# A change to a kernel

A Trainium2 kernel in raw Bass. Each change is traced through the code before it is run; then its result is given, and at the end why.

## The inputs

From the reference program:

~~~python
D_MODEL = 1024
BATCH = 1
SEQ = 256
DEPTH = 1
D_INNER = D_MODEL
M_WIDTH = D_INNER // 2
M_HEADS = 4
M_HEAD_DIM = M_WIDTH // M_HEADS
H_WIDTH = D_INNER - M_WIDTH
H_GROUPS = 8
HYENA_ORDER = 2
N_DIR = 2
CHUNK = 128
FILTER_EMB = 33
FILTER_HIDDEN = 64
N_SIN = 3
DECAY_TARGET = 1e-2
FAST_DECAY_PCT = 0.3
SLOW_DECAY_PCT = 1.5
D_FF = 4 * D_MODEL
N_GATE = 2 * N_DIR * M_HEADS
EPS = 1e-6
OFF_MQ = 0
OFF_MK = OFF_MQ + M_WIDTH
OFF_HV = OFF_MK + M_WIDTH
OFF_HX1 = OFF_HV + H_WIDTH
OFF_HX2 = OFF_HX1 + H_WIDTH
N_CONV = OFF_HX2 + H_WIDTH
OFF_MV = N_CONV
OFF_MO = OFF_MV + M_WIDTH
OFF_GATE = OFF_MO + M_WIDTH
N_IN = OFF_GATE + N_GATE
MIX_WIDTH = D_MODEL
ATTN_WIDTH = MIX_WIDTH // 2
POOL_WIDTH = MIX_WIDTH - ATTN_WIDTH
N_HEADS = 8
HEAD_DIM = ATTN_WIDTH // N_HEADS
DILATED_BRANCHES = ((128, 1), (512, 4), (2048, 16))
MAX_SPAN = 2048
Q_BLOCK = 128
POOL_WINDOWS = (2, 4, 8, 16)
POOL_GROUP = POOL_WIDTH // len(POOL_WINDOWS)
PEER_HEADS = 8
PEER_NKEYS = 128
N_MOD = 6
def setup_inputs(seed=0):
    out = dict(first_inputs(seed))
    for name, value in second_inputs(seed + 1).items():
        if name != "x":
            out[name + "_2"] = value
    return out
def setup_inputs(seed=0):
    import zlib
    import numpy as np
    out = dict(_drawn_inputs(seed))
    spreads = {}
    factors = {'b_ada_2': 7.25, 'norm1_g_2': 7.321, 'pool_scale_2': 5.168, 'norm2_g_2': 4.818}
    for name, (base, spread) in spreads.items():
        noise = np.random.default_rng([zlib.crc32(name.encode()), seed]).standard_normal(out[name].shape)
        drawn = base * np.exp(spread * noise) if base else spread * noise
        out[name] = __import__('jax').numpy.asarray(drawn.astype(out[name].dtype))
    for name, factor in factors.items():
        out[name] = (out[name] * factor).astype(out[name].dtype)
    return out
~~~

## The kernel

This version passes the check below. Parts that the changes do not touch are left out, as marked.

~~~python
import math
from contextlib import ExitStack
import numpy as np
import concourse.bass as bass
import concourse.mybir as mybir
P = 128
T = 256
TT = T // P
D = 1024
DC = D // P
FF = 4 * D
HALF = 512
HC = HALF // P
M_HEADS = 4
FILTER_EMB, FILTER_HIDDEN = 33, 64
A_HEADS, A_DIM = 8, 64
HEAD_ORDER = (0, 2, 4, 6, 1, 3, 5, 7)
BRANCHES = ((128, 1), (512, 4), (2048, 16))
WINDOWS = (2, 4, 8, 16)
PAD = 16
PEER_HEADS, NKEYS, TOPK = 8, 128, 16
SLOTS = PEER_HEADS * TOPK
GROUPS = 8
N_MOD = 6
EPS = 1e-6
NEG = -1e30
LOWEST = -3.0e38
BESIDE = 36
GROUP = 4
RING = 4
TILE = D
# ... lines 32 to 34 left out
ALU = mybir.AluOpType
ACT = mybir.ActivationFunctionType
AX = mybir.AxisListType
STREAM = {}
# ... lines 39 to 43 left out
N_TILES = _at
COLS = {}
# ... lines 46 to 52 left out
N_COLS = _at
CONST = {}
# ... lines 55 to 58 left out
N_CONST = _at
# ... lines 60 to 68 left out
COUNT_AT = A_HEADS * P + A_HEADS * T
ATT_COLS = COUNT_AT + HC * T
class Queue:
    def __init__(self, engine, sem):
        self.engine, self.sem, self.n, self.i, self.per = engine, sem, 32, None, 0
        engine.sem_inc(sem, self.n)
    def after(self, *steps):
        for sem, value in steps:
            self.engine.wait_ge(sem, value)
    def mark(self, instruction):
        instruction.then_inc(self.sem, 1)
        self.n += 1
        return (self.sem, self.n if self.i is None else self.n + self.i * self.per)
    def enter(self, i, per):
        self.i, self.per, self.first = i, per, self.n
    def again(self, i):
        self.i, self.n = i, self.first
    def leave(self, trips):
        assert self.n == self.first + self.per, (self.n - self.first, self.per)
        self.n = self.first + trips * self.per
        self.i = None
        return (self.sem, self.n)
    def before(self, nth):
        assert self.first + nth > self.per
        return (self.sem, self.i * self.per + (self.first + nth - self.per))
    def last(self):
        return (self.sem, self.n)
    def here(self, nth):
        return (self.sem, self.i * self.per + (self.first + nth))
    def last_at(self, back=0):
        return (self.sem, self.i * self.per + (self.n + back))
def build(nc, x_d, tiles_d, u_d, v_d, ada_d, cols_d, const_d, const1_d, att_d, gate_w_d, f1_d, f23_d, f4_d,
          fbias_d, poolw_d, keys_d, out_d):
    ctx = ExitStack()
    with ctx:
        def sem(name):
            return ctx.enter_context(nc.semaphore(name))
        def sb(name, shape, stack=ctx, dt=F32):
            return stack.enter_context(nc.sbuf_tensor(name, [P, *shape], dt))
        PE = Queue(nc.tensor, sem("pe_steps"))
        VE = Queue(nc.vector, sem("vector_steps"))
        SE = Queue(nc.scalar, sem("scalar_steps"))
        GP = Queue(nc.gpsimd, sem("gpsimd_steps"))
        banks = [ctx.enter_context(nc.psum_tensor(f"bank{n}", [P, 512], F32)) for n in range(8)]
        freed = {}
        def free(*numbers):
            PE.after(*(freed[b] for b in numbers if b in freed))
# ... lines 116 to 128 left out
        def col(name, c=0, n=1, rows=P):
            return cols[0:rows, COLS[name] + c:COLS[name] + c + n]
        def col_at(name, c):
            return cols[:, bass.ds(c + COLS[name], 1)]
        def cst(name, n, rows=P):
            return const[0:rows, CONST[name]:CONST[name] + n]
        ident, ones = cst("ident", P), cst("ones", P)
        iota = cst("iota", P)
        eps_col = cst("eps", 1)
        def load(engine, name, out, in_):
            s = sem("loaded_" + name)
            engine.dma_start(out, in_).then_inc(s, 16)
            return (s, 16)
        tables = [0]
        def load_table(function):
            n = tables[0]
            tables[0] += 1
            SE.mark(nc.scalar.activation(table_out[:, n:n + 1], eps_col, function))
# ... lines 147 to 149 left out
        def fetch(k, j, source):
            nc.sync.wait_ge(half_used, 2 * j + 2)
            nc.sync.dma_start(ring[:, k, :], source.rearrange("a p n -> p (a n)")).then_inc(tile_loaded[k], 16)
        def arrived(k, j):
            return (tile_loaded[k], (j - k) * (16 // RING) + 16)
        def used(j, half=1):
            return (half_used, j * 2 + (half + 1 + 2 * RING))
# ... lines 157 to 173 left out
        def parts_of(j, half):
            return (half_split, (j - whole[0]) * 2 + (half + 1))
        def add_parts(out, weight, moving, start, stop):
            nc.tensor.matmul(out, weight[0], moving[0], start=start, stop=False)
            nc.tensor.matmul(out, weight[0], moving[1], start=False, stop=False)
            return nc.tensor.matmul(out, weight[1], moving[0], start=False, stop=stop)
        def product3(out, k, j, rhs, first=True, last=True, inputs=None):
            for half in range(2):
                PE.after(parts_of(j, half), *(inputs[half:half + 1] if inputs else ()))
                for c in range(half * DC // 2, (half + 1) * DC // 2):
                    at = slice(c * P, (c + 1) * P)
                    mm = add_parts(out, (w_hi[:, k % 2, at], w_lo[:, k % 2, at]), rhs(c), first and c == 0,
                                   last and c == DC - 1)
                mm.then_inc(half_used, 1)
        def block(k, c):
            return ring[:, k, c * P:(c + 1) * P]
        def product(out, k, j, rhs, first=True, last=True):
            PE.after(arrived(k, j))
            for c in range(DC):
                mm = nc.tensor.matmul(out, block(k, c), rhs(c), start=first and c == 0, stop=last and c == DC - 1)
                if c % (DC // 2) == DC // 2 - 1:
                    mm.then_inc(half_used, 1)
        def h_parts(c):
            return h_hi[:, c, :], h_lo[:, c, :]
        def into_parts(src, at, ready):
            SE.after(*ready)
            s = SE.mark(nc.scalar.copy(h_hi[:, at:at + 2, :], src))
            VE.after(s)
            return VE.mark(nc.vector.tensor_tensor(h_lo[:, at:at + 2, :], src, h_hi[:, at:at + 2, :],
                                                   ALU.subtract))
# ... lines 204 to 236 left out
            def __init__(self, dst, squares):
                self.dst, self.squares, self.steps = dst, squares, 2 if squares else 1
                self.frees = [(SE, self.steps * (k + 1)) for k in range(RING)]
            def __call__(self, k, chunk, psum, done):
                SE.after(done)
                SE.mark(nc.scalar.copy(self.dst[:, bass.ds(chunk, 1), :], psum.unsqueeze(1)))
                if self.squares:
                    add_square(k, psum)
        def copied_layer(name, n, dst, squares=False, last=False, inputs=None):
            evict = Evict(dst, squares)
            queues = [(SE, evict.steps * RING)] + ([(GP, RING)] if squares else [])
            return linear(name, n, evict, queues, last=last, inputs=inputs)
        def values(name, v_sb, scale=None):
            base = STREAM[name]
            for k in range(RING):
# ... lines 252 to 270 left out
        def inverse_root(summed, bank, width=D):
            SE.after(summed)
            root = freed[bank] = SE.mark(nc.scalar.activation(rstd[:, :], banks[bank][:, 0:T], ACT.Sqrt,
                                                              bias=eps_col, scale=1.0 / width))
            VE.after(root)
            return VE.mark(nc.vector.reciprocal(rstd[:, :], rstd[:, :]))
        def inverse_rms(bank, ready):
            PE.after(ready)
            free(bank)
            return inverse_root(PE.mark(nc.tensor.matmul(banks[bank][:, 0:T], ones, sumsq[:, :], start=True,
                                                         stop=True)), bank)
        def add_square(k, chunk):
            SE.after(GP.before(k + 1))
            s = SE.mark(nc.scalar.activation(square[:, k, :], chunk, ACT.Square))
            GP.after(s, GP.last_at() if k else GP.before(GP.per))
            GP.mark(nc.gpsimd.tensor_tensor(sumsq[:, :], sumsq[:, :], square[:, k, :], ALU.add))
        def clear_sumsq():
            GP.after(GP.mark(nc.gpsimd.memset(sumsq[:, :], 0.0)))
        def chunk_square(src, c, bank, ready, square=square):
            SE.after(ready)
            if c >= RING:
                SE.after(squared[c - RING])
            else:
                squared.clear() if c == 0 else None
                free(bank)
            PE.after(SE.mark(nc.scalar.activation(square[:, c % RING, :], src[:, c, :], ACT.Square)))
            squared.append(PE.mark(nc.tensor.matmul(banks[bank][:, 0:T], ones, square[:, c % RING, :],
                                                    start=c == 0, stop=c == DC - 1)))
            return squared[-1]
        squared = []
        def part_chunk(src, c, gain, ready, shift=None):
            SE.after(ready)
            rounded = SE.mark(nc.scalar.activation(h_hi[:, c, :], src[:, c, :], ACT.Identity,
# ... lines 304 to 306 left out
            if shift is None:
                rest = nc.vector.scalar_tensor_tensor(h_lo[:, c, :], src[:, c, :], gain, h_hi[:, c, :], ALU.mult,
                                                      ALU.subtract)
            else:
                rest = nc.vector.scalar_tensor_tensor(h_lo[:, c, :], src[:, c, :], shift, h_hi[:, c, :], ALU.add,
                                                      ALU.subtract)
            return VE.mark(rest)
        def residual_chunk(y, c, gain):
            GP.after(VE.mark(nc.vector.scalar_tensor_tensor(y[:, c, :], y[:, c, :], gain, rstd[:, :], ALU.mult,
                                                            ALU.mult)))
            return GP.mark(nc.gpsimd.tensor_tensor(xT[:, c, :], xT[:, c, :], y[:, c, :], ALU.add))
        def adaptive_parts(tmp, normed, shift):
            VE.after(normed)
            steps = []
            for c in range(DC):
                s = VE.mark(nc.vector.scalar_tensor_tensor(tmp[:, c, :], xT[:, c, :], gain[:, c:c + 1], rstd[:, :],
                                                           ALU.mult, ALU.mult))
                if c:
                    steps.append(part_chunk(tmp, c - 1, None, products, modulation(shift, c - 1)))
                products = s
            steps.append(part_chunk(tmp, DC - 1, None, products, modulation(shift, DC - 1)))
            return [steps[DC // 2 - 1], steps[DC - 1]]
        def modulation(n, c):
            return mod[:, n * DC + c:n * DC + c + 1]
        def adaptive_gain(name, scale):
            return VE.mark(nc.vector.scalar_tensor_tensor(gain[:, :], mod[:, scale * DC:(scale + 1) * DC], 1.0,
                                                          col(name, 0, DC), ALU.add, ALU.mult))
        loaded_x = load(nc.sync, "x", xT[:, :, :], x_d)
# ... lines 335 to 340 left out
        with ExitStack() as one:
# ... lines 342 to 362 left out
            def c1v(name, n, rows=P):
                return c1[0:rows, CONST1[name]:CONST1[name] + n]
# ... lines 365 to 388 left out
            def filter_layer(n, lhsT, rhs, ready):
                H = FILTER_HIDDEN
                PE.after(*ready)
                free(5)
                mm = PE.mark(nc.tensor.matmul(banks[5][0:H, 0:T], lhsT, rhs, start=True, stop=True))
# ... lines 394 to 411 left out
            def input_gates():
                PE.after(whole_ready, loaded_gw)
                free(6)
                for c in range(DC):
                    mm = nc.tensor.matmul(banks[6][0:16, 0:T], gate_w[:, c, :], scratch[:, c, :], start=c == 0,
                                        stop=c == DC - 1)
                VE.after(PE.mark(mm))
                s = freed[6] = VE.mark(nc.vector.tensor_tensor(gates[0:16, :], banks[6][0:16, 0:T], rstd[0:16, :],
                                                               ALU.mult))
                SE.after(s)
                return SE.mark(nc.scalar.activation(gates[0:16, :], gates[0:16, :], ACT.Identity,
                                                    bias=col("b_gates", rows=16)))
            scaled = square
            def taps(k, at, ready):
                dst, z = cv_room[:, bass.ds(at, 1), :], scaled[:, k:k + 1, :]
                SE.after(ready)
                s = SE.mark(nc.scalar.activation(dst, z, ACT.Identity, bias=col_at("conv_b", at - 1),
                                                 scale=col_at("tap1", at - 1)))
                VE.after(s)
                right, left = dst[:, :, 1:T], dst[:, :, 0:T - 1]
                s = VE.mark(nc.vector.scalar_tensor_tensor(right, z[:, :, 0:T - 1], col_at("tap0", at - 1), right,
                                                           ALU.mult, ALU.add))
                VE.after(s)
                return VE.mark(nc.vector.scalar_tensor_tensor(left, z[:, :, 1:T], col_at("tap2", at - 1), left,
                                                              ALU.mult, ALU.add))
            class Conv:
                frees = [(VE, 3 * k + 1) for k in range(RING)]
                def __call__(self, k, chunk, psum, done):
                    VE.after(done, VE.before(3 * k + 6) if k < RING - 1 else VE.here(3))
                    VE.mark(nc.vector.tensor_tensor(scaled[:, k, :], psum, rstd[:, :], ALU.mult))
                    taps((k - 1) % RING, chunk, VE.here(3 * k - 2) if k else VE.before(3 * RING - 2))
            cleared = VE.mark(nc.vector.memset(scaled[:, RING - 1, :], 0.0))
            VE.after(cleared)
# ... lines 445 to 470 left out
            def row(name):
                return rows[name][0:M_HEADS, :, :]
# ... lines 473 to 484 left out
            def bank_row(b):
                return banks[b][0:M_HEADS, :].rearrange("p (d t) -> p d t", d=2)
            SE.after(gates_rows)
            s = SE.mark(nc.scalar.activation(row("row_a"), bank_row(5), ACT.Abs))
            SE.after(s)
            s = SE.mark(nc.scalar.activation(row("row_a"), row("row_a"), ACT.Exp, scale=-1.0))
            SE.after(s)
            s = SE.mark(nc.scalar.activation(row("row_a"), row("row_a"), ACT.Ln, bias=1.0))
            VE.after(s)
            s = VE.mark(nc.vector.scalar_tensor_tensor(row("lf"), bank_row(5), 0.0, row("row_a"), ALU.min,
                                                       ALU.subtract))
            freed[5] = s
            VE.after(s)
            scan_ones = ones[0:M_HEADS, 0:1].to_broadcast([M_HEADS, T])
            def along(name, d):
                return rows[name][0:M_HEADS, 0, :] if d == 0 else rows[name][0:M_HEADS, 1, ::-1]
            for d in range(2):
                s = VE.mark(nc.vector.tensor_tensor_scan(along("csum", d), scan_ones, along("lf", d), 0.0,
# ... lines 503 to 553 left out
            zx_ready = s
            def forward(z, ready):
                PE.after(ready)
                free(0, 1, 2, 3)
                done = []
                for f in range(TT):
                    at = slice(f * P, (f + 1) * P)
                    for b, mat in ((2 * f, fwd_cos), (2 * f + 1, fwd_sin)):
                        for t in range(TT):
                            mm = nc.tensor.matmul(banks[b][:, :], mat[:, t, at], z[:, t, :], start=t == 0,
                                                  stop=t == TT - 1)
                    done.append(PE.mark(mm))
                return done
# ... lines 567 to 575 left out
            def spectrum(dst, matrix, src, b):
                free(b)
                for t in range(TT):
                    mm = nc.tensor.matmul(banks[b][:, :], matrix(t), src(t), start=t == 0, stop=t == TT - 1)
                mm = PE.mark(mm)
                SE.after(mm)
                freed[b] = SE.mark(nc.scalar.copy(dst, banks[b][:, :]))
                return freed[b]
            def filter_spectra(o):
                for f in range(TT):
                    at = slice(f * P, (f + 1) * P)
                    spectrum(spec_r[o][:, f, :], lambda t: fwd_cos[:, t, at], lambda t: ks[:, o, t, :], 4)
                    m = (lambda t: fwd_sin_a[:, t, :]) if f == 0 else (lambda t: fwd_sin[:, t, at])
                    spectrum(spec_i[o][:, f, :], m, lambda t: kf[:, o, t, :], 5)
                spectra[o] = spectrum(spec_n[o][:, :], lambda t: fwd_cos_a[:, t, :], lambda t: ks[:, o, t, :], 6)
# ... lines 591 to 593 left out
            def multiply_spectra(order, done):
                VE.after(spectra[order])
                for f in range(TT):
                    re, im = banks[2 * f][:, :], banks[2 * f + 1][:, :]
                    k_r, k_i = spec_r[order][:, f, :], spec_i[order][:, f, :]
                    k_n = spec_n[order][:, :] if f == 0 else k_r
                    VE.after(done[f])
                    VE.mark(nc.vector.tensor_tensor(yr[:, f, :], re, k_r, ALU.mult))
# ... lines 602 to 618 left out
            def mlstm_head(h):
                scores, peaks, negms, gate = banks[4], banks[5], banks[6], banks[7]
                den = peaks
                PE.after(qk_ready, rows_ready)
# ... lines 623 to 630 left out
                split((h + 1) % RING, STREAM["ogate"] + h + 1)
                product3(gate[:, 0:T], h, STREAM["ogate"] + h, h_parts)
                VE.after(mm, ccol_ready)
                SE.after(mm)
                for t in range(TT):
# ... lines 636 to 638 left out
                    for d in range(2):
                        at = (d * TT + t) * M_HEADS + h
                        e = SE.mark(nc.scalar.activation(k_tok[:, t, d * T:(d + 1) * T],
                                                         k_tok[:, t, d * T:(d + 1) * T], ACT.Exp,
                                                         bias=ccol[:, at:at + 1]))
                    VE.after(e)
                    s = VE.mark(nc.vector.scalar_tensor_tensor(
                        k_tok[:, t, :].rearrange("p (d n) -> p d n", d=2),
                        scores[:, t * T:(t + 1) * T].unsqueeze(1).to_broadcast([P, 2, T]), float(P) ** -0.5,
                        k_tok[:, t, :].rearrange("p (d n) -> p d n", d=2), ALU.mult, ALU.mult))
                g = freed[6] = SE.mark(nc.scalar.activation(guard[:, :], negms[:, :], ACT.Exp))
                VE.after(used(STREAM["ogate"] + h))
                freed[7] = VE.mark(nc.vector.tensor_tensor(og[:, h, :], gate[:, 0:T], rstd[:, :], ALU.mult))
                PE.after(s)
                for t in range(TT):
# ... lines 654 to 692 left out
            group_root = {"head": rows["lf"][:, 0, :], "group": rows["row_a"][:, 0, :]}
            def add_group_squares(name, bank, src, c, sq, ready):
                SE.after(ready)
                PE.after(SE.mark(nc.scalar.activation(sq[:, c, :], src[:, c, :], ACT.Square)))
                sums = c1v(name + "_sums", HC * GROUPS)[:, c * GROUPS:(c + 1) * GROUPS]
                if c == 0:
                    free(bank)
                return PE.mark(nc.tensor.matmul(banks[bank][0:GROUPS, 0:T], sums, sq[:, c, :], start=c == 0,
                                                stop=c == HC - 1))
            def inverse_roots(name, bank, summed, n):
                SE.after(summed)
                root = group_root[name][0:GROUPS, :]
                freed[bank] = SE.mark(nc.scalar.activation(root, banks[bank][0:GROUPS, 0:T], ACT.Sqrt,
                                                           bias=eps_col[0:GROUPS, :], scale=1.0 / n))
                VE.after(freed[bank])
                return VE.mark(nc.vector.reciprocal(root, root))
            def group_normalise(name, src, dst_at, room, gain_name, ready):
                PE.after(ready)
                free(room, room + 1)
                steps = []
# ... lines 713 to 766 left out
        with ExitStack() as two:
# ... lines 768 to 770 left out
            NQ = N_MOD * D // (2 * RING)
# ... lines 772 to 781 left out
            def added(half, b):
                return VE.before(b + 1 if half else 2 * b + 2)
            def ada_load(half, i, b):
                q = RING * half + b
                for step in (begun, added(half, b)):
                    nc.sync.wait_ge(*step)
                nc.sync.dma_start(ada_w[b][:, :], ada_d[bass.ds(i, 1), :, q * NQ:(q + 1) * NQ]
                                  .rearrange("a p n -> p (a n)")).then_inc(ada_loaded[b], 16)
            def ada_add(half, i, b):
                VE.after(added(half, b))
                q = RING * half + b
                VE.after((ada_loaded[b], i * 16 + 16 + half * DC * 16))
                dst = acc[:, q * NQ:(q + 1) * NQ]
                VE.mark(nc.vector.scalar_tensor_tensor(dst, ada_w[b][:, :], sc[:, bass.ds(i, 1)], dst,
                                                       ALU.mult, ALU.add))
            relu = sb("relu", [RING, T], two)
            class Relu2:
                frees = [(VE, 2 * k + 1) for k in range(RING)]
                def __call__(self, k, chunk, psum, done):
                    VE.after(done, GP.before(2 * k + 2))
                    s = VE.mark(nc.vector.scalar_tensor_tensor(relu[:, k, :], psum, 0.0, rstd[:, :], ALU.max,
                                                               ALU.mult))
# ... lines 804 to 806 left out
                    SE.after(s)
                    rounded = SE.mark(nc.scalar.activation(ff_hi[:, bass.ds(chunk, 1), :], relu[:, k:k + 1, :],
                                                           ACT.Square))
                    GP.after(squared, rounded)
                    GP.mark(nc.gpsimd.tensor_tensor(ff_lo[:, bass.ds(chunk, 1), :], square[:, k:k + 1, :],
                                                    ff_hi[:, bass.ds(chunk, 1), :], ALU.subtract))
                    ada_add(0, VE.i, k)
            VE.after(normed)
# ... lines 815 to 821 left out
            with nc.Fori(0, DC) as i:
                SE.enter(i, 2)
                GP.enter(i, 1)
                VE.enter(i, RING)
                for k in range(RING):
                    fetch(k, base + i * RING + k, tiles_d[bass.ds(base + i * RING + k, 1)])
                    ada_load(1, i, k)
                PE.after(SE.before(SE.per))
                for k in range(RING):
                    j = base + i * RING + k
                    split((k + 1) % RING, j + 1)
                    product3(banks[4][:, 0:T], k, j, lambda c: (ff_hi[:, k * DC + c, :], ff_lo[:, k * DC + c, :]),
                             first=k == 0, last=k == RING - 1)
                    ada_add(1, i, k)
                SE.after(used(base + i * RING + RING - 1))
                SE.mark(nc.scalar.copy(yT[:, bass.ds(i, 1), :], banks[4][:, 0:T].unsqueeze(1)))
                add_square(0, banks[4][:, 0:T])
            y_ready = freed[4] = SE.leave(DC)
            summed = GP.leave(DC)
            acc_ready = VE.leave(DC)
            normed = inverse_rms(5, summed)
            PE.after(acc_ready)
# ... lines 844 to 859 left out
        with ExitStack() as three:
# ... lines 861 to 891 left out
            def scores(t, first_bank):
                S = (t + 1) * P
                per_bank = 512 // S
                at = A_HEADS * P * t
                bias = att[:, at:at + A_HEADS * S].rearrange("p (h s) -> p h s", h=A_HEADS)
                for n_bank in range(A_HEADS // per_bank):
                    b = first_bank + n_bank
# ... lines 899 to 907 left out
                    s = freed[b] = VE.mark(nc.vector.scalar_tensor_tensor(
                        probs[t][:, hs, :], banks[b][:, :].rearrange("p (h s) -> p h s", s=S), A_DIM ** -0.5,
                        bias[:, hs, :], ALU.mult, ALU.add))
                return s
            def exponentials(t, ready):
                p, st = probs[t], stats[t]
                VE.after(ready)
                VE.after(VE.mark(nc.vector.tensor_reduce(st[:, 0, :], p[:, :, :], AX.X, ALU.max)))
                s = VE.mark(nc.vector.tensor_scalar(st[:, 0, :], st[:, 0, :], -1.0, None, ALU.mult))
                SE.after(s)
                for h in range(A_HEADS):
                    s = SE.mark(nc.scalar.activation(p[:, h, :], p[:, h, :], ACT.Exp, bias=st[:, 0, h:h + 1],
                                                     accum_out=st[:, 1, h:h + 1]))
                return s
            def divide_by_sums(t, ready):
                p, st = probs[t], stats[t]
                VE.after(ready)
                VE.after(VE.mark(nc.vector.reciprocal(st[:, 2, :], st[:, 1, :])))
                return VE.mark(nc.vector.tensor_tensor(p[:, :, :], p[:, :, :], st[:, 2, :].unsqueeze(2)
                                                       .to_broadcast([P, A_HEADS, (t + 1) * P]), ALU.mult))
            def transpose_probs(t, room, ready):
                PE.after(ready)
                for k in range(t + 1):
                    for g in range(2):
# ... lines 932 to 940 left out
            out_banks = (6, 7)
            def attend(t, ready):
                PE.after(ready)
                for n, h in enumerate(HEAD_ORDER):
                    lo = A_DIM * (h % 2)
                    bank, at = banks[out_banks[h // 4]], (h // 2 % 2) * T + t * P
                    for k in range(t + 1):
                        mm = nc.tensor.matmul(bank[lo:lo + A_DIM, at:at + P],
                                              v_sb[:, k, h * A_DIM:(h + 1) * A_DIM], pT[t][:, k, n, :],
                                              start=k == 0, stop=k == t)
                return PE.mark(mm)
# ... lines 952 to 977 left out
                VE.after(s)
                mixed_ready = VE.mark(nc.vector.tensor_tensor(mixed[:, g, :], mixed[:, g, :],
                                                              up[:, g, PAD:PAD + T], ALU.subtract))
            PE.after(v_ready)
            free(*out_banks)
            attend(1, transposed)
            transposed = transpose_probs(0, (2, 3), normed)
            att_done = attend(0, transposed)
            load_table(ACT.Sqrt)
            PE.after(mixed_ready, loaded_poolw)
            for g in range(HC):
                free(g)
                pooled = PE.mark(nc.tensor.matmul(banks[g][:, 0:T], poolw[:, g, :], mixed[:, g, :], start=True,
                                                  stop=True))
                VE.after(pooled)
                pool_ready = freed[g] = VE.mark(nc.vector.tensor_scalar(mixT[:, HC + g, :], banks[g][:, 0:T],
                                                                        col("pool_scale", g), None, ALU.mult))
            SE.after(att_done)
            for n, b in enumerate(out_banks):
                s = freed[b] = SE.mark(nc.scalar.copy(mixT[:, 2 * n:2 * n + 2, :],
                                                      banks[b][:, :].rearrange("p (a n) -> p a n", a=2)))
                att_ready = into_parts(mixT[:, 2 * n:2 * n + 2, :], 2 * n, [s])
            for c in (HC, HC + 2):
                pool_ready = into_parts(mixT[:, c:c + 2, :], c, [pool_ready])
            h_ready = [att_ready, pool_ready]
            class AddGated:
                frees = [(VE, k + 1) for k in range(RING)]
                def __call__(self, k, chunk, psum, done):
                    VE.after(done)
                    dst = xT[:, bass.ds(chunk, 1), :]
                    s = VE.mark(nc.vector.scalar_tensor_tensor(dst, psum.unsqueeze(1),
                                                               mod[:, bass.ds(chunk + 2 * DC, 1)], dst,
                                                               ALU.mult, ALU.add))
                    SE.after(s)
                    add_square(k, dst[:, 0, :])
            clear_sumsq()
            x_ready, _, summed = linear("out2", DC, AddGated(), [(VE, RING), (SE, RING), (GP, RING)],
                                        inputs=h_ready)
            VE.after(x_ready, adaptive_gain("norm2", 4))
            h_ready = adaptive_parts(scratch, inverse_rms(5, summed), 3)
            SE.after(h_ready[1])
        before_peer.close()
        acts = sb("acts", [NKEYS, T])
        pq = acts[:, 0:2 * PEER_HEADS, :]
        keys = sb("keys", [2, P])
        slotT = sb("slotT", [4, T + GROUP])
        def view(at, a, b):
            return acts[:, at:at + DC, :].rearrange("p n t -> p (n t)").rearrange("p (a b) -> p a b", a=a)
        score, second = view(96, 2 * PEER_HEADS, NKEYS), view(104, 2 * PEER_HEADS, NKEYS)
        left = view(112, 2 * PEER_HEADS, NKEYS)
        h_whole = view(120, DC, T)
        GP.after(h_ready[1], SE.last(), PE.last())
        loaded_keys = load(nc.gpsimd, "keys", keys[:, :, :], keys_d)
        (pq_ready,) = copied_layer("peer_q", 2 * PEER_HEADS, pq, last=True, inputs=h_ready)
        PE.after(pq_ready, loaded_keys)
        with ExitStack() as four:
            cand, pairs = score, left
            top_v = sb("top_v", [2 * PEER_HEADS, TOPK], four)
            top_i = sb("top_i", [2 * PEER_HEADS, TOPK], four, U32)
            best2 = sb("best2", [TT, PEER_HEADS, TOPK], four)
            best_i = sb("best_i", [PEER_HEADS, TOPK], four, U32)
            pos_i = sb("pos_i", [PEER_HEADS, TOPK], four, U32)
            key_f = sb("key_f", [2 * PEER_HEADS, TOPK], four)
            pos_f = sb("pos_f", [2, PEER_HEADS, TOPK], four)
            peak = sb("best_peak", [PEER_HEADS], four)
            zsum = sb("zsum", [TT, PEER_HEADS], four)
            slot2 = sb("slot2", [TT, 3, SLOTS], four)
            VE.after(pq_ready)
            whole_ready = VE.mark(nc.vector.tensor_tensor(h_whole, h_hi[:, :, :], h_lo[:, :, :], ALU.add))
            free(*range(8))
            for t in range(TT):
                for g in range(4):
                    for n in range(4):
                        hp = 4 * g + n
                        mm = nc.tensor.matmul(banks[4 * t + g][:, n * P:(n + 1) * P], pq[:, hp, t * P:(t + 1) * P],
                                              keys[:, hp % 2, :], start=True, stop=True)
                scored = PE.mark(mm)
            SE.after(scored)
            for t, dst in ((0, score), (1, second)):
                for g in range(4):
                    s = freed[4 * t + g] = SE.mark(nc.scalar.copy(
                        dst[:, 4 * g:4 * g + 4, :], banks[4 * t + g][:, :].rearrange("p (h s) -> p h s", h=4)))
            scores_ready = s
            PE.after(scores_ready, whole_ready)
            def activate(first, n, in_parts):
                base = N_TILES + first
                with nc.Fori(0, n // RING) as i:
                    SE.enter(i, RING)
                    for k in range(RING):
                        fetch(k, base + i * RING + k, u_d[bass.ds(i * RING + first + k, 1)])
                    for k in range(RING):
                        j = base + i * RING + k
                        PE.after(SE.before(k + 1))
                        if in_parts:
                            split((k + 1) % RING, j + 1)
                            product3(banks[k][:, 0:T], k, j, h_parts)
                        else:
                            product(banks[k][:, 0:T], k, j, lambda c: h_whole[:, c, :])
                        SE.after(used(j))
                        SE.mark(nc.scalar.activation(acts[:, bass.ds(i * RING + first + k, 1), :],
                                                     banks[k][:, 0:T].unsqueeze(1), ACT.Gelu))
                return SE.leave(n // RING)
            load_table(ACT.Gelu)
            activate(0, BESIDE, False)
            whole[0] += BESIDE
            def top16(n, src, rest, values, indices, ready):
                VE.after(*ready)
                for r in range(n):
                    s = VE.mark(nc.vector.max(values(r, 0), src(r)))
# ... lines 1087 to 1097 left out
            def eight(a):
                return lambda r, half: a[:, r, 8 * half:8 * half + 8]
            for t in range(TT):
                src = score if t == 0 else second
                best_v, slot = best2[:, t, :, :], slot2[:, t, :, :]
                s = top16(2 * PEER_HEADS, lambda r: src[:, r, :], lambda r: left[:, r, :], eight(top_v),
# ... lines 1104 to 1106 left out
                cand4 = cand[:, :, :].rearrange("p r k -> p (r k)").rearrange("p (h a b) -> p h a b", a=TOPK, b=TOPK)
                first = v4[:, :, 0, :].unsqueeze(3).to_broadcast([P, PEER_HEADS, TOPK, TOPK])
                other = v4[:, :, 1, :].unsqueeze(2).to_broadcast([P, PEER_HEADS, TOPK, TOPK])
                s = VE.mark(nc.vector.tensor_tensor(cand4, first, other, ALU.add))
                kf_ready = VE.mark(nc.vector.tensor_copy(key_f[:, :, :], top_i[:, :, :]))
                cand_r = cand[:, :, :].rearrange("p r k -> p (r k)").rearrange("p (h n) -> p h n", h=PEER_HEADS)
# ... lines 1113 to 1115 left out
                VE.after(s)
                s = VE.mark(nc.vector.tensor_copy(peak[:, :].unsqueeze(2), best_v[:, :, 0:1]))
                VE.after(s)
                s = VE.mark(nc.vector.tensor_tensor(best_v, best_v,
                                                    peak[:, :].unsqueeze(2).to_broadcast([P, PEER_HEADS, TOPK]),
                                                    ALU.subtract))
                for c, (op, n) in enumerate(((ALU.logical_shift_right, 4), (ALU.bitwise_and, TOPK - 1))):
                    s = VE.mark(nc.vector.tensor_single_scalar(pos_i[:, :, :], best_i[:, :, :], n, op))
                    VE.after(s)
                    s = VE.mark(nc.vector.tensor_copy(pos_f[:, c, :, :], pos_i[:, :, :]))
                    VE.after(s)
                VE.after(kf_ready)
                k4 = key_f[:, :, :].rearrange("p (h c) k -> p h c k", c=2)
                pairs4 = left[:, :, :].rearrange("p r k -> p (r k)").rearrange("p (h a b) -> p h a b", a=TOPK,
                                                                              b=TOPK)
                count = iota[:, 0:TOPK].unsqueeze(1).unsqueeze(1).to_broadcast([P, PEER_HEADS, TOPK, TOPK])
                for c in range(2):
                    place = pos_f[:, c, :, :].unsqueeze(3).to_broadcast([P, PEER_HEADS, TOPK, TOPK])
                    table = k4[:, :, c, :].unsqueeze(2).to_broadcast([P, PEER_HEADS, TOPK, TOPK])
                    s = VE.mark(nc.vector.tensor_tensor(pairs4, place, count, ALU.is_equal))
                    VE.after(s)
                    s = VE.mark(nc.vector.tensor_tensor(pairs4, pairs4, table, ALU.mult))
                    VE.after(s)
                    s = VE.mark(nc.vector.tensor_reduce(
                        slot[:, 2 * c, :].rearrange("p (h k) -> p h k", h=PEER_HEADS), pairs4, AX.X, ALU.add))
                    VE.after(s)
            SE.after(s)
            flat = best2[:, :, :, :].rearrange("p t h k -> p (t h) k")
            s = SE.mark(nc.scalar.activation(flat, flat, ACT.Exp))
            VE.after(s)
            zs = zsum[:, :, :].rearrange("p t h -> p (t h)")
            s = VE.mark(nc.vector.tensor_reduce(zs, flat, AX.X, ALU.add))
            VE.after(s)
            s = VE.mark(nc.vector.reciprocal(zs, zs))
            VE.after(s)
            for t in range(TT):
                s = VE.mark(nc.vector.tensor_tensor(
                    slot2[:, t, 1, :].rearrange("p (h k) -> p h k", h=PEER_HEADS), best2[:, t, :, :],
                    zsum[:, t, :].unsqueeze(2).to_broadcast([P, PEER_HEADS, TOPK]), ALU.mult))
            load_table(ACT.Gelu)
            split(0, N_TILES + BESIDE)
            acts_ready = activate(BESIDE, NKEYS - BESIDE, True)
            PE.after(s)
            for t in range(TT):
                free(4 + t)
                for n in range(3):
                    mm = nc.tensor.transpose(banks[4 + t][:, n * P:(n + 1) * P], slot2[:, t, n, :], ident)
                mm = PE.mark(mm)
                VE.after(mm)
                slots_ready = freed[4 + t] = VE.mark(nc.vector.tensor_copy(
                    slotT[:, 0:3, t * P:(t + 1) * P], banks[4 + t][:, 0:3 * P].rearrange("p (n k) -> p n k", n=3)))
            VE.after(slots_ready)
            slots_ready = VE.mark(nc.vector.tensor_scalar(slotT[:, 3, 0:T], slotT[:, 1, 0:T], -1.0, None,
                                                          ALU.mult))
        BODY = 4
        five = ctx.enter_context(ExitStack())
        hot1 = [sb(f"hot1_{b}", [GROUP, NKEYS], five) for b in range(2)]
        hot2 = [sb(f"hot2_{b}", [GROUP, NKEYS], five) for b in range(BODY)]
        def against_keys(row, at):
            shape = [P, GROUP, NKEYS]
            return (iota.unsqueeze(1).to_broadcast(shape),
                    slotT[:, row, bass.ds(at, GROUP)].unsqueeze(2).to_broadcast(shape))
        def one_hot(b, at, *wait_for):
            VE.after(*wait_for)
            return VE.mark(nc.vector.tensor_tensor(hot1[b][:, :, :], *against_keys(0, at), ALU.is_equal))
        VE.after(VE.mark(nc.vector.memset(slotT[:, :, T:T + GROUP], 0.0)))
        GP.after(slots_ready)
        SE.after(slots_ready)
        VE.after(slots_ready, acts_ready)
        PE.after(acts_ready, one_hot(0, 0))
        free(*range(BODY))
        per = 2
        trips = T // (BODY * GROUP)
        with nc.Fori(0, trips) as i:
            PE.enter(i, BODY)
            VE.enter(i, BODY * per)
            GP.enter(i, BODY)
            SE.enter(i, 2 * BODY)
            for b in range(BODY):
                at = i * (BODY * GROUP) + b * GROUP
                made1 = VE.before(BODY * per - 1) if b == 0 else VE.last_at(-1)
                GP.after(PE.before(b + 1))
                diff = GP.mark(nc.gpsimd.tensor_tensor(hot2[b][:, :, :], *against_keys(2, at), ALU.subtract))
                SE.after(diff)
                SE.after(SE.mark(nc.scalar.activation(hot2[b][:, :, :], hot2[b][:, :, :], ACT.Square)))
                for n in range(GROUP):
                    made2 = nc.scalar.activation(hot2[b][:, n, :], hot2[b][:, n, :], ACT.Relu,
                                                 scale=slotT[:, 3, bass.ds(at + n, 1)],
                                                 bias=slotT[:, 1, bass.ds(at + n, 1)])
                made2 = SE.mark(made2)
                PE.after(made1, made2, VE.before((b + 1) * per))
                for n in range(GROUP):
                    mm = nc.tensor.matmul(banks[b][:, n * P:(n + 1) * P], hot2[b][:, n, :], hot1[b % 2][:, n, :],
                                          start=True, stop=True)
                ahead = PE.before(BODY) if b == 0 else PE.last_at()
                multiplied = PE.mark(mm)
                one_hot((b + 1) % 2, at + GROUP, ahead)
                VE.after(multiplied)
                dst = acts[:, :, bass.ds(at, GROUP)]
                VE.mark(nc.vector.tensor_tensor(dst, banks[b][:, :].rearrange("p (n e) -> p e n", n=GROUP), dst,
                                                ALU.mult))
        PE.leave(trips)
        gated = VE.leave(trips)
        GP.leave(trips)
        SE.leave(trips)
        PE.after(gated)
        zeros = cst("zeros", HALF)
        for b in range(4):
            nc.tensor.matmul(banks[b][:, :], zeros[:, 0:P], zeros, start=True, stop=False, skip_group_check=True)
        base = N_TILES + NKEYS
        five.close()
        g_hi, g_lo = sb("g_hi", [2, T], dt=F32R), sb("g_lo", [2, T], dt=F32R)
        def split_acts(k, n):
            src = acts[:, bass.ds(n, 1), :]
            b = slice(k % 2, k % 2 + 1)
            nc.scalar.copy(g_hi[:, b, :], src)
            return lambda: nc.vector.tensor_tensor(g_lo[:, b, :], src, g_hi[:, b, :], ALU.subtract)
        load_table(ACT.Sqrt)
        SE.after(gated)
        VE.after(SE.mark(nc.scalar.copy(g_hi[:, 0:1, :], acts[:, 0:1, :])))
        PE.after(VE.mark(nc.vector.tensor_tensor(g_lo[:, 0:1, :], acts[:, 0:1, :], g_hi[:, 0:1, :], ALU.subtract)))
        def add_experts(i, follow=True):
            for k in range(RING):
                fetch(k, base + i * RING + k, v_d[bass.ds(i * RING + k, 1)])
            for k in range(RING):
                j = base + i * RING + k
                if follow or k < RING - 1:
                    split((k + 1) % RING, j + 1, lambda: split_acts(k + 1, i * RING + k + 1))
                product_of_half_banks(k, j, (g_hi[:, k % 2, :], g_lo[:, k % 2, :]))
        def product_of_half_banks(k, j, gates):
            for half in range(2):
                PE.after(parts_of(j, half))
                for c in range(half * DC // 2, (half + 1) * DC // 2):
                    at = slice(c * P, (c + 1) * P)
                    out = banks[c // 2][:, (c % 2) * T:(c % 2 + 1) * T]
                    for w, g in ((w_hi, gates[0]), (w_hi, gates[1]), (w_lo, gates[0])):
                        mm = nc.tensor.matmul(out, w[:, k % 2, at], g, start=False, stop=False,
                                              skip_group_check=True)
                mm.then_inc(half_used, 1)
        with nc.Fori(0, NKEYS // RING - 1) as i:
            add_experts(i)
        add_experts(NKEYS // RING - 1, False)
        for b in range(4):
            mm = nc.tensor.matmul(banks[b][:, :], zeros[:, 0:P], zeros, start=False, stop=True,
                                  skip_group_check=True)
        y_done = PE.mark(mm)
        VE.after(y_done)
        for c in range(DC):
            x_ready = VE.mark(nc.vector.scalar_tensor_tensor(
                xT[:, c, :], banks[c // 2][:, (c % 2) * T:(c % 2 + 1) * T], mod[:, 5 * DC + c:5 * DC + c + 1],
                xT[:, c, :], ALU.mult, ALU.add))
            summed = chunk_square(xT, c, 4, x_ready, acts[:, 2 * DC:2 * DC + RING, :])
        VE.after(inverse_root(summed, 4))
        outT = acts[:, 0:DC, :]
        stored = sem("stored")
        for c in range(DC):
            out_ready = VE.mark(nc.vector.scalar_tensor_tensor(outT[:, c, :], xT[:, c, :], col("final", c),
                                                               rstd[:, :], ALU.mult, ALU.mult))
            if c % 2:
                nc.sync.wait_ge(*out_ready)
                nc.sync.dma_start(out_d[:, c - 1:c + 1, :], outT[:, c - 1:c + 1, :]).then_inc(stored, 16)
        nc.sync.wait_ge(stored, 16 * DC // 2)
def constants():
    def pack(table, n_cols, parts):
        out = np.zeros((P, n_cols), np.float32)
        for name, a in parts.items():
            a = np.asarray(a, np.float64).astype(np.float32)
            out[:a.shape[0], table[name]:table[name] + a.shape[1]] = a
        return out
# ... lines 1285 to 1292 left out
    head_sums = np.tile((np.arange(HC)[:, None] == np.arange(GROUPS) // 2).reshape(1, -1), (P, 1))
    const = pack(CONST, N_CONST, {
        "ident": np.eye(P), "ones": np.ones((P, P)),
        "iota": np.tile(lanes, (P, 1)), "eps": np.full((P, 1), EPS),
# ... lines 1297 to 1307 left out
    def by_tile(a):
        return a.reshape(TT, P, -1).transpose(1, 0, 2).reshape(P, -1)
# ... lines 1310 to 1332 left out
    for n in range(TT):
        S = (n + 1) * P
# ... lines 1335 to 1341 left out
    att.append(np.tile(counts.reshape(1, -1), (P, 1)))
    return const, const1, np.concatenate(att, axis=1).astype(np.float32)
def kernel(**inputs):
# ... lines 1345 to 1347 left out
    def by_chunk(w):
        return w.reshape(DC, P, -1, P).transpose(2, 1, 0, 3).reshape(-1, P, TILE)
    def by_rows(w):
        return w.reshape(RING, 2, P, HALF).transpose(0, 2, 1, 3).reshape(RING, P, TILE)
# ... lines 1352 to 1360 left out
    def put(name, v, rows=P):
        v = v.reshape(-1, rows).T
        cols[:rows, COLS[name]:COLS[name] + v.shape[1]] = v
# ... lines 1364 to 1376 left out
    arrays = {
        "x": a["x"][0].T.reshape(DC, P, T).transpose(1, 0, 2),
        "tiles": tiles,
        "experts_u": a["peer_u_2"][0].reshape(NKEYS, P, DC, P).transpose(0, 3, 2, 1).reshape(NKEYS, P, TILE),
        "experts_v": a["peer_v_2"][0].reshape(NKEYS, P, TILE),
        "w_ada": a["w_ada_2"][0].reshape(DC, P, N_MOD * D),
        "cols": cols, "const": const, "const1": const1, "att": att,
# ... lines 1384 to 1393 left out
    args = [nc.dram_tensor(k, v.shape, F32, kind="ExternalInput").ap() for k, v in arrays.items()]
    args.append(nc.dram_tensor("out", (P, DC, T), F32, kind="ExternalOutput").ap())
# ... lines 1396 to 1399 left out
~~~

## The check

Each version is built for the chip and then run in the instruction-level simulator with its race detector on. The run must end, and the outputs must be finite and agree with the reference within bounds. A version can fail by a data race, a semaphore race, a deadlock, NaN or inf, wrong values, a read of memory that it has not written, or a refusal by the build. The simulator fills memory that was never written with NaN and refuses most reads of bytes that still belong to an earlier tile.

## Change 1, to the kernel above

~~~diff
--- before.py
+++ after.py
@@ -1020,7 +1020,7 @@
         acts = sb("acts", [NKEYS, T])
         pq = acts[:, 0:2 * PEER_HEADS, :]
         keys = sb("keys", [2, P])
-        slotT = sb("slotT", [4, T + GROUP])
+        slotT = sb("slotT", [3, T + GROUP])
         def view(at, a, b):
             return acts[:, at:at + DC, :].rearrange("p n t -> p (n t)").rearrange("p (a b) -> p a b", a=a)
         score, second = view(96, 2 * PEER_HEADS, NKEYS), view(104, 2 * PEER_HEADS, NKEYS)
@@ -1164,9 +1164,6 @@
                 VE.after(mm)
                 slots_ready = freed[4 + t] = VE.mark(nc.vector.tensor_copy(
                     slotT[:, 0:3, t * P:(t + 1) * P], banks[4 + t][:, 0:3 * P].rearrange("p (n k) -> p n k", n=3)))
-            VE.after(slots_ready)
-            slots_ready = VE.mark(nc.vector.tensor_scalar(slotT[:, 3, 0:T], slotT[:, 1, 0:T], -1.0, None,
-                                                          ALU.mult))
         BODY = 4
         five = ctx.enter_context(ExitStack())
         hot1 = [sb(f"hot1_{b}", [GROUP, NKEYS], five) for b in range(2)]
@@ -1178,45 +1175,48 @@
         def one_hot(b, at, *wait_for):
             VE.after(*wait_for)
             return VE.mark(nc.vector.tensor_tensor(hot1[b][:, :, :], *against_keys(0, at), ALU.is_equal))
+        def gate_rows(queue, b, at, ready):
+            queue.after(ready)
+            gate = slotT[:, 1, bass.ds(at, GROUP)].unsqueeze(2).to_broadcast([P, GROUP, NKEYS])
+            return queue.mark(queue.engine.tensor_tensor(hot1[b][:, :, :], hot1[b][:, :, :], gate, ALU.mult))
         VE.after(VE.mark(nc.vector.memset(slotT[:, :, T:T + GROUP], 0.0)))
         GP.after(slots_ready)
-        SE.after(slots_ready)
         VE.after(slots_ready, acts_ready)
-        PE.after(acts_ready, one_hot(0, 0))
+        PE.after(acts_ready)
         free(*range(BODY))
-        per = 2
+        gate_rows(GP, 0, 0, one_hot(0, 0))
+        PRODUCTS, VE_PER, GP_PER = (3, 5, 8, 10), 10, 6
         trips = T // (BODY * GROUP)
         with nc.Fori(0, trips) as i:
             PE.enter(i, BODY)
-            VE.enter(i, BODY * per)
-            GP.enter(i, BODY)
+            VE.enter(i, VE_PER)
+            GP.enter(i, GP_PER)
             SE.enter(i, 2 * BODY)
+            rows_made = GP.before(GP_PER)
             for b in range(BODY):
                 at = i * (BODY * GROUP) + b * GROUP
-                made1 = VE.before(BODY * per - 1) if b == 0 else VE.last_at(-1)
                 GP.after(PE.before(b + 1))
                 diff = GP.mark(nc.gpsimd.tensor_tensor(hot2[b][:, :, :], *against_keys(2, at), ALU.subtract))
                 SE.after(diff)
                 SE.after(SE.mark(nc.scalar.activation(hot2[b][:, :, :], hot2[b][:, :, :], ACT.Square)))
-                for n in range(GROUP):
-                    made2 = nc.scalar.activation(hot2[b][:, n, :], hot2[b][:, n, :], ACT.Relu,
-                                                 scale=slotT[:, 3, bass.ds(at + n, 1)],
-                                                 bias=slotT[:, 1, bass.ds(at + n, 1)])
-                made2 = SE.mark(made2)
-                PE.after(made1, made2, VE.before((b + 1) * per))
+                made2 = SE.mark(nc.scalar.activation(hot2[b][:, :, :], hot2[b][:, :, :], ACT.Relu, scale=-1.0,
+                                                     bias=1.0))
+                PE.after(rows_made, made2, VE.before(PRODUCTS[b]))
                 for n in range(GROUP):
                     mm = nc.tensor.matmul(banks[b][:, n * P:(n + 1) * P], hot2[b][:, n, :], hot1[b % 2][:, n, :],
                                           start=True, stop=True)
                 ahead = PE.before(BODY) if b == 0 else PE.last_at()
                 multiplied = PE.mark(mm)
-                one_hot((b + 1) % 2, at + GROUP, ahead)
+                rows_made = one_hot((b + 1) % 2, at + GROUP, ahead)
+                rows_made = gate_rows(GP if b % 2 else VE, (b + 1) % 2, at + GROUP, rows_made)
                 VE.after(multiplied)
                 dst = acts[:, :, bass.ds(at, GROUP)]
                 VE.mark(nc.vector.tensor_tensor(dst, banks[b][:, :].rearrange("p (n e) -> p e n", n=GROUP), dst,
                                                 ALU.mult))
+                assert VE.n == VE.first + PRODUCTS[b]
         PE.leave(trips)
         gated = VE.leave(trips)
-        GP.leave(trips)
+        hot_free = GP.leave(trips)
         SE.leave(trips)
         PE.after(gated)
         zeros = cst("zeros", HALF)
@@ -1231,7 +1231,7 @@
             nc.scalar.copy(g_hi[:, b, :], src)
             return lambda: nc.vector.tensor_tensor(g_lo[:, b, :], src, g_hi[:, b, :], ALU.subtract)
         load_table(ACT.Sqrt)
-        SE.after(gated)
+        SE.after(gated, hot_free)
         VE.after(SE.mark(nc.scalar.copy(g_hi[:, 0:1, :], acts[:, 0:1, :])))
         PE.after(VE.mark(nc.vector.tensor_tensor(g_lo[:, 0:1, :], acts[:, 0:1, :], g_hi[:, 0:1, :], ALU.subtract)))
         def add_experts(i, follow=True):
~~~

### Trace

1. Hunks in order.
 - `slotT` goes from `[4, T + GROUP]` to `[3, T + GROUP]`.
 - The VE `tensor_scalar` that wrote row 3 (the negated gate) is removed with its wait, so `slots_ready` stays the second transposed copy.
 - New `gate_rows(queue, b, at, ready)` multiplies `hot1[b]` in place by slotT row 1, on VE or GP.
 - `SE.after(slots_ready)` goes. `PE.after(acts_ready, one_hot(0, 0))` becomes `PE.after(acts_ready)` plus a prologue gating on GP.
 - Loop: VE counts 10 per trip, GP 6, SE 8, PE 4. Four scaled Relus become one plain Relu. `made1` becomes `rows_made`, and the bank wait uses `PRODUCTS`.
 - After the loop, `hot_free = GP.leave(trips)` is added to SE's wait before `g_hi`.

2. Row 3 of `slotT`. Its only reader was the old `scale=slotT[:, 3, ...]`, which is gone. Rows 0, 1 and 2 are read by `one_hot`, `gate_rows` and the GP subtract. The copy `slotT[:, 0:3, ...]` fits the new shape. The last index is at = 240 + 12 = 252, so `at + GROUP` spans 256 to 259, inside 260 columns and filled by the `memset`. Storage shrinks by 1040 bytes per partition.

3. Counts, VE first.
 - b=0: one_hot, gate on VE (`b % 2` is 0), product: 3.
 - b=1: one_hot, product: 5.
 - b=2: one_hot, gate, product: 8.
 - b=3: one_hot, product: 10.
 These match `PRODUCTS = (3, 5, 8, 10)`, the in-loop assert and `VE_PER`.
 - GP: diff0, diff1, gate (b=1), diff2, diff3, gate (b=3): 6, as `GP_PER`.
 - SE: a Square and a Relu mark per body, 8. PE: 4.
 The `leave` asserts hold. `before` asserts `first + nth > per`; every queue starts at 32, so 32 + 3 > 10 holds.

4. Is the first matmul's wait right? `rows_made = GP.before(GP_PER)` gives `i*6 + first`. In trip 0 that is GP's count at `enter`, whose last mark is the prologue gating of `hot1[0]`. In trip 1 it is first + 6, the b=3 gate of trip 0, which wrote `hot1[(3+1) % 2]`, that is `hot1[0]`, for the tokens starting at 12 + 4 = 16. Trip 1 starts at token 16. Trip 15 waits on first + 90, the gate of trip 14.

5. Other bodies. b=1 uses `hot1[1]`, gated on VE in b=0, and `rows_made` is that VE mark. b=2 uses `hot1[0]`, gated on GP in b=1. b=3 uses `hot1[1]`, gated on VE in b=2. In each, `rows_made` was overwritten by the gating's return value, so PE waits for the multiply as well as the comparison.

6. Overwriting `hot1` while something still uses it? At b=0 `one_hot(1, ...)` waits for `PE.before(BODY)`, the previous trip's b=3, the last reader of `hot1[1]`. At b=1 `one_hot(0, ...)` waits for `PE.last_at()`, evaluated before `multiplied` is marked, hence b=0's matmuls, which read `hot1[0]`. b=2 and b=3 follow likewise. The earlier GP gate of `hot1[0]` is ordered through PE: those matmuls waited for GP, and VE waits for the matmuls. `gate_rows` begins with `queue.after(ready)`, covering same-engine read-after-write on VE, where the Trainium skill's VectorE page says program order alone can return stale data.

7. The PSUM banks. Before writing `banks[b]`, PE waits on `VE.before(PRODUCTS[b])`, which is `first + 10(i-1) + PRODUCTS[b]`, the product that read that bank one trip earlier. In trip 0 that value lies at or below `first`; `free(*range(BODY))` and `acts_ready` cover the banks. Within a trip VE reads bank b after `VE.after(multiplied)`, while PE moves to another bank.

8. Deadlock? GP's gate at b=1 stands ahead of diff2. It needs VE's one_hot(b=1), behind VE's product(b=0), which needs PE b=0. PE b=0 needs diff0, its SE steps and the previous gate, all earlier. PE b=1 needs diff1, which GP issues before that gate, and VE's gate in b=0, which precedes the product of b=0. PE b=2 needs the b=1 gate and diff2, both then reachable. The b=3 gate needs one_hot(b=3), after product b=2 and so PE b=2; diff3 precedes it. In the next trip diff0 needs only PE's previous b=0. Every edge runs backward in program order, so no cycle forms.

9. Removed waits. SE no longer reads `slotT`; its first write to `hot2[b]` follows `SE.after(diff)`, and GP's diff follows `GP.after(slots_ready)`. So reuse of the `four` area by `hot2` is ordered by GP. The last `slots_ready` mark follows the transposes of `slot2` and all earlier VE steps. `hot1` is first written by VE after `slots_ready, acts_ready`. PE's lost one_hot wait returns through the GP gate. Nobody reads the padding before the memset: GP's gate waits for a one_hot that VE issued after waiting on the memset's mark.

10. `hot2` on SE. Square waits for diff, Relu waits for Square's mark, PE waits for `made2`, and the next diff waits for `PE.before(b + 1)`. One Relu covers all four groups and is itself marked, so nothing unmarked remains.

11. Values. Key differences d are whole numbers up to 127, so `relu(1 - d*d)` is exactly 1 at d=0 and 0 otherwise. The gate now multiplies the 0/1 row. The contraction over slots has the same term, gate on the other factor, with no new rounding. Padding rows give gate 0 and are never multiplied into a used token.

12. Legality. `queue.engine` is `nc.vector` or `nc.gpsimd`. The GP operands are SBUF fp32, partitions starting at 0, with a broadcast like the one `against_keys` already gives to GP; no PSUM is touched, which the Trainium skill's GPSIMD page forbids. Immediate `bias=1.0` appears on the `Ln` activation, `scale=-1.0` on `Exp`.

13. The tail. `five.close()` may let `g_hi` and `g_lo`, 2 KiB each, fall on `hot1[0]` and `hot1[1]`. The final trip's GP gate still writes `hot1[0]` after its one_hot; product b=3 on VE does not wait for that gate, so `gated` alone would leave it racing with `g_hi`. `SE.after(gated, hot_free)` waits for first + 96, precisely that gate. `g_lo` on VE waits for the SE mark, which carries the order on.

14. No printed line yields a fault. The riskiest access is the last, otherwise unread GP write to `hot1[0]`, against the first `g_hi` write; `SE.after(gated, hot_free)` closes it. The calls of the omitted `split` are unchanged. The forecast is a pass.

Verdict before the run: it passes the check (chance of passing: 92 in 100).

### Result

The version passed the check.

## Why change 1 passed

A near version failed with a data race:

~~~text
RaceCondition: Single-core race (core 0)
WRITE(g_hi) without proper synchronization with prior op WRITE(hot1_0) which is Pool instruction #218, but this WRITE is only synchronized with Pool instructions through #217.
Prior Instruction I-6650 :  PL TensorTensor out=[dt.float32@hot1_0_set:[[512, 128], [1, 512]]] in=[dt.float32@hot1_0_set:[[512, 128], [1, 512]], dt.float32@slotT_set:R[Pool_tmp_6655][[780, 128], [1, 4], [0, 128]]] op=AluOpType.mult  update:S[gpsimd_steps]++1
Current Instruction I-6680 : ACT TensorCopy wait:S[vector_steps]>=879 out=[dt.float32r@g_hi_set:[[512, 128], [1, 256]]] in=[dt.float32@acts_set:[[32768, 128], [1, 256]]]  update:S[scalar_steps]++1
~~~

From that version to this one:

~~~diff
--- before.py
+++ after.py
@@ -1217,5 +1217,5 @@
         PE.leave(trips)
         gated = VE.leave(trips)
-        GP.leave(trips)
+        hot_free = GP.leave(trips)
         SE.leave(trips)
         PE.after(gated)
@@ -1232,5 +1232,5 @@
             return lambda: nc.vector.tensor_tensor(g_lo[:, b, :], src, g_hi[:, b, :], ALU.subtract)
         load_table(ACT.Sqrt)
-        SE.after(gated)
+        SE.after(gated, hot_free)
         VE.after(SE.mark(nc.scalar.copy(g_hi[:, 0:1, :], acts[:, 0:1, :])))
         PE.after(VE.mark(nc.vector.tensor_tensor(g_lo[:, 0:1, :], acts[:, 0:1, :], g_hi[:, 0:1, :], ALU.subtract)))
~~~

The weakest place is the end of the token loop. At b=3 the order is `one_hot(0, ...)`, `gate_rows(GP, 0, ...)` on GP, then the VE product. In the last trip that gate prepares tokens 256 to 259, so no matmul reads it. The VE product waits on `multiplied`, not on the gate, so `gated` does not cover it.

`five.close()` then frees `hot1`, and `g_hi` lands on `hot1_0`, as the message shows. In this version `hot_free = GP.leave(trips)` is the count first + 16 × 6 = first + 96, the last gate, and `SE.after(gated, hot_free)` holds the first `g_hi` copy until it is done.

The near version dropped that value. Its message names a Pool `mult` on `hot1_0`, #218, against the ScalarE copy into `g_hi`, which waits only on `vector_steps` >= 879 and is ordered through Pool #217, likely the b=3 `diff`, reached through the matmul.

The rule comes from the code and the message: before freed bytes are rewritten, the writer must be ordered after every engine's last access to them, including one with no reader. In the old loop GP's only instruction, the `diff`, fed each body's matmuls, so `gated` covered it.

On a chip. No chip run of this version is shown, and a pass in the simulator leaves that open.

The trace in hindsight. Step 13 decided it: the GP gate that nothing reads, the possible reuse of `hot1[0]` by `g_hi`, and `hot_free` equal to first + 96 with 6 GP marks in each of 16 trips. The near version's message settles the doubt in "may let": `g_hi` does overlap `hot1_0`. That `g_lo` falls on `hot1[1]` stays unshown. The pass agrees with the counts of steps 3, 4 and 7. Step 14's remark on `split` rests partly on left-out lines, but its printed calls are unchanged.

To carry over. When a look-ahead write inside a loop moves to another engine, check that the last trip's unread write is waited for before its buffer is closed and reused, since the consumer chain no longer covers it.
